# Shorter tail for the last chunk of the gate stage: half-width final tiles, split norm statistics, spread-out results, and retimed K/V stores and attention start

A Trainium2 kernel in Tile, reviewed for correctness before it was run.

## The reference

~~~python
import math
import jax, jax.numpy as jnp
from jax import lax
import numpy as np
D_MODEL = 1024
BATCH = 1
SEQ = 512
DEPTH = 2
DEC_BATCH = 1
DEC_SEQ = 1024
PAST_LEN = 128
N_HEADS = 8
N_KV_HEADS = 2
HEAD_DIM = 64
ATT_WIDTH = N_HEADS * HEAD_DIM
KV_WIDTH = N_KV_HEADS * HEAD_DIM
WINDOW = 128
BLOCK = 128
ROPE_DIM = HEAD_DIM // 4
ROPE_THETA = 500000.0
F_GROUPS = 4
F_GROUP_DIM = 128
F_WIDTH = F_GROUPS * F_GROUP_DIM
PLE_DIM = 256
EPS = 1e-6
SPLITS = [ATT_WIDTH, KV_WIDTH, KV_WIDTH, ATT_WIDTH, F_WIDTH, F_WIDTH, D_MODEL, D_MODEL]
IN_WIDTH = sum(SPLITS)
SPLIT_IDX = list(np.cumsum(SPLITS)[:-1])
kernel_name = "hybrid_window_gqa_fnet_gated_encoder"
def rmsnorm(x, g):
    xf = x.astype(jnp.float32)
    y = xf * lax.rsqrt(jnp.mean(xf * xf, axis=-1, keepdims=True) + EPS)
    return (y * g.astype(jnp.float32)).astype(x.dtype)
def partial_rope(x, pos):
    half = ROPE_DIM // 2
    inv_freq = ROPE_THETA ** (-jnp.arange(0, ROPE_DIM, 2, dtype=jnp.float32) / ROPE_DIM)
    ang = pos.astype(jnp.float32)[:, None] * inv_freq[None, :]
    cos = jnp.cos(ang)[None, :, None, :].astype(x.dtype)
    sin = jnp.sin(ang)[None, :, None, :].astype(x.dtype)
    x1 = x[..., :half]
    x2 = x[..., half:ROPE_DIM]
    return jnp.concatenate([x1 * cos - x2 * sin, x2 * cos + x1 * sin, x[..., ROPE_DIM:]], axis=-1)
def band_attention(q, k, v, sink):
    B, S = q.shape[0], q.shape[1]
    nb = S // BLOCK
    R = N_HEADS // N_KV_HEADS
    qb = q.reshape(B, nb, BLOCK, N_KV_HEADS, R, HEAD_DIM)
    pad = ((0, 0), (BLOCK, BLOCK), (0, 0), (0, 0))
    kp = jnp.pad(k, pad).reshape(B, nb + 2, BLOCK, N_KV_HEADS, HEAD_DIM)
    vp = jnp.pad(v, pad).reshape(B, nb + 2, BLOCK, N_KV_HEADS, HEAD_DIM)
    kw = jnp.concatenate([kp[:, :-2], kp[:, 1:-1], kp[:, 2:]], axis=2)
    vw = jnp.concatenate([vp[:, :-2], vp[:, 1:-1], vp[:, 2:]], axis=2)
    s = jnp.einsum('bnqgrd,bnkgd->bngrqk', qb, kw).astype(jnp.float32) * (1.0 / math.sqrt(HEAD_DIM))
    qi = jnp.arange(BLOCK)[:, None]
    ki = jnp.arange(3 * BLOCK)[None, :]
    rel = ki - BLOCK - qi
    jpos = jnp.arange(nb)[:, None, None] * BLOCK + (ki - BLOCK)[None]
    valid = (jnp.abs(rel)[None] <= WINDOW) & (jpos >= 0) & (jpos < S)
    s = jnp.where(valid[None, :, None, None], s, -1e30)
    sk = sink.astype(jnp.float32).reshape(N_KV_HEADS, R)[None, None, :, :, None, None]
    m = jnp.maximum(jnp.max(s, axis=-1, keepdims=True), sk)
    e = jnp.exp(s - m)
    pr = (e / (jnp.sum(e, axis=-1, keepdims=True) + jnp.exp(sk - m))).astype(v.dtype)
    o = jnp.einsum('bngrqk,bnkgd->bnqgrd', pr, vw)
    return o.reshape(B, S, ATT_WIDTH)
def fourier_mix(u, w_fmix):
    B, S = u.shape[0], u.shape[1]
    ug = u.reshape(B, S, F_GROUPS, F_GROUP_DIM).astype(jnp.float32)
    f = jnp.real(jnp.fft.fft2(ug, axes=(1, 3), norm='ortho')).astype(u.dtype)
    y = jnp.einsum('bsgc,gcd->bsgd', f, w_fmix)
    return y.reshape(B, S, F_WIDTH)
def trunk(x, p, ln1, w_in, sink, w_fmix, w_ao, w_fo, w_out, w_pe, ln_pg, w_pg, ln_f):
    B, S, _ = x.shape
    pos = jnp.arange(S)
    h = x
    for i in range(DEPTH):
        hn = rmsnorm(h, ln1[i])
        z = hn @ w_in[i]
        q, k, v, ga, uf, gf, mga, mgf = jnp.split(z, SPLIT_IDX, axis=-1)
        q = partial_rope(q.reshape(B, S, N_HEADS, HEAD_DIM), pos)
        k = partial_rope(k.reshape(B, S, N_KV_HEADS, HEAD_DIM), pos)
        v = v.reshape(B, S, N_KV_HEADS, HEAD_DIM)
        a = band_attention(q, k, v, sink[i]) * jax.nn.silu(ga)
        f = fourier_mix(uf, w_fmix[i]) * jax.nn.silu(gf)
        merged = jax.nn.sigmoid(mga) * (a @ w_ao[i]) + jax.nn.sigmoid(mgf) * (f @ w_fo[i])
        h = h + merged @ w_out[i]
        gate = jax.nn.sigmoid(rmsnorm(h, ln_pg[i]) @ w_pg[i])
        h = h + (p[i].astype(h.dtype) @ w_pe[i]) * gate
    return rmsnorm(h, ln_f)
def setup_inputs(seed: int = 0) -> dict:
    key = jax.random.key(seed)
    ks = jax.random.split(key, 16)
    f32 = jnp.float32
    nrm = lambda k, shape, scale: jax.random.normal(k, shape, f32) * scale
    return {
        "x_prompt": nrm(ks[0], (BATCH, SEQ, D_MODEL), 1.0),
        "x_sample": nrm(ks[1], (DEC_BATCH, DEC_SEQ, D_MODEL), 1.0),
        "p_prompt": nrm(ks[2], (DEPTH, BATCH, SEQ, PLE_DIM), 1.0),
        "p_sample": nrm(ks[3], (DEPTH, DEC_BATCH, DEC_SEQ, PLE_DIM), 1.0),
        "ln1": 1.0 + nrm(ks[4], (DEPTH, D_MODEL), 0.01),
        "w_in": nrm(ks[5], (DEPTH, D_MODEL, IN_WIDTH), D_MODEL ** -0.5),
        "sink": nrm(ks[6], (DEPTH, N_HEADS), 0.5),
        "w_fmix": nrm(ks[7], (DEPTH, F_GROUPS, F_GROUP_DIM, F_GROUP_DIM), F_GROUP_DIM ** -0.5),
        "w_ao": nrm(ks[8], (DEPTH, ATT_WIDTH, D_MODEL), ATT_WIDTH ** -0.5),
        "w_fo": nrm(ks[9], (DEPTH, F_WIDTH, D_MODEL), F_WIDTH ** -0.5),
        "w_out": nrm(ks[10], (DEPTH, D_MODEL, D_MODEL), 0.5 * D_MODEL ** -0.5),
        "w_pe": nrm(ks[11], (DEPTH, PLE_DIM, D_MODEL), 0.5 * PLE_DIM ** -0.5),
        "ln_pg": 1.0 + nrm(ks[12], (DEPTH, D_MODEL), 0.01),
        "w_pg": nrm(ks[13], (DEPTH, D_MODEL, D_MODEL), D_MODEL ** -0.5),
        "ln_f": 1.0 + nrm(ks[14], (D_MODEL,), 0.01),
    }
def reference(x_prompt, x_sample, p_prompt, p_sample, ln1, w_in, sink, w_fmix, w_ao, w_fo,
              w_out, w_pe, ln_pg, w_pg, ln_f):
    y_prompt = trunk(x_prompt, p_prompt, ln1, w_in, sink, w_fmix, w_ao, w_fo, w_out, w_pe, ln_pg, w_pg, ln_f)
    y_sample = trunk(x_sample, p_sample, ln1, w_in, sink, w_fmix, w_ao, w_fo, w_out, w_pe, ln_pg, w_pg, ln_f)
    return (y_prompt, y_sample)
_drawn_inputs = setup_inputs
def setup_inputs(seed=0):
    import zlib
    import numpy as np
    out = dict(_drawn_inputs(seed))
    spreads = {}
    factors = {'ln1': 8.0, 'sink': 8.0, 'ln_pg': 8.0, 'ln_f': 5.745}
    for name, (base, spread) in spreads.items():
        noise = np.random.default_rng([zlib.crc32(name.encode()), seed]).standard_normal(out[name].shape)
        drawn = base * np.exp(spread * noise) if base else spread * noise
        out[name] = __import__('jax').numpy.asarray(drawn.astype(out[name].dtype))
    for name, factor in factors.items():
        out[name] = (out[name] * factor).astype(out[name].dtype)
    return out
~~~

## The kernel before

This version passed the check below.

Parts that the change does not touch are left out, as marked.

~~~python
import math
from contextlib import ExitStack
import numpy as np
import concourse.bass as bass
import concourse.tile as tile
from concourse import mybir
from concourse._compat import with_exitstack
F32 = mybir.dt.float32
F32R = mybir.dt.float32r
I32 = mybir.dt.int32
AF = mybir.ActivationFunctionType
ALU = mybir.AluOpType
PSUM = bass.MemoryType.PSUM
DRAM = bass.MemoryType.DRAM
P = 128
D = 1024
KD = D // P
DEPTH = 2
T = 512
SEQS = ((0, 512, (0,)), (1, 1024, (1, 2)))
CHUNK_SEQ = (0, 1, 1)
CHUNK_POS = (0, 0, 512)
NCH = 3
EPS = 1e-6
MT_K, MT_V, MT_Q, MT_GA, MT_U, MT_GF, MT_G = 0, 1, 2, 6, 10, 14, 18
NMT = 34
PAIR = (1, 2)
BUFS = dict(act=45, wt=0, scr=16, tiny=12, stat=20)
PS_BUFS = dict(mm=3, sc=2, o=1, misc=2)
@with_exitstack
def trunk(ctx: ExitStack, tc: tile.TileContext, x, p, w_in, w_af, w_out, w_pe, w_pg, w_fm,
          ln, sink, rope, ident, mask, dftc, tab0, tab1, alt, y):
    nc = tc.nc
    V, S, G, PE, SY = nc.vector, nc.scalar, nc.gpsimd, nc.tensor, nc.sync
    cpool = ctx.enter_context(tc.tile_pool(name="const", bufs=1))
    sb = ctx.enter_context(tc.tile_pool(name="sb", bufs=1))
    ps = ctx.enter_context(tc.tile_pool(name="ps", bufs=1, space=PSUM))
    dr = ctx.enter_context(tc.tile_pool(name="dr", bufs=1, space=DRAM))
    count, turn = [0], [0]
    def nm(s):
        count[0] += 1
        return f"{s}{count[0]}"
    def sbt(shape, dt, tag, bufs=None):
        return sb.tile(shape, dt, tag=tag, name=nm(tag), bufs=bufs or BUFS[tag])
    def scr():
        return sbt([P, T], F32, "scr")
    def big(shape, dt=F32):
        return sbt(shape, dt, "act")
    def wt(shape, dt=F32):
        return sbt(shape, dt, "act")
    def pst(tag):
        return ps.tile([P, T], F32, tag=tag, name=nm(tag), bufs=PS_BUFS[tag])
    def any_ps():
        turn[0] += 1
        return pst(("mm", "sc", "mm", "sc", "mm", "o")[turn[0] % 6])
    def mm_ps():
        return pst("mm")
    def dram(shape, name):
        return dr.tile(shape, F32, tag=name, name=name)
    def f(t):
        return t.bitcast(F32)
    def hi_lo(hi, lo, src, lo_eng):
        S.copy(hi, src)
        lo_eng.tensor_tensor(lo, src, f(hi), op=ALU.subtract)
    def halves(src, lo_eng):
        t = big([P, 2, T], F32R)
        hi_lo(t[:, 0, :], t[:, 1, :], src, lo_eng)
        return t
    def mm3_steps(out, ws, xs, each):
        n = len(ws)
        for i, ((wh, wl), (xh, xl)) in enumerate(zip(ws, xs)):
            PE.matmul(out, wh, xh, start=i == 0, stop=False)
            PE.matmul(out, wh, xl, start=False, stop=False)
            PE.matmul(out, wl, xh, start=False, stop=i == n - 1)
            if (i + 1) % each == 0 and i + 1 < n:
                yield
    def mm3(out, ws, xs):
        for _ in mm3_steps(out, ws, xs, len(ws)):
            pass
    ln_sb = cpool.tile([P, 5, KD], F32, tag="ln_sb", name="ln_sb")
    mean_sb = cpool.tile([P, 1], F32, tag="mean_sb", name="mean_sb")
    V.memset(mean_sb, 1.0 / D)
    ident_sb = cpool.tile([P, P], F32, tag="ident_sb", name="ident_sb")
    mask_sb = cpool.tile([P, 3 * P], F32, tag="mask_sb", name="mask_sb")
    sink_sb = cpool.tile([P, DEPTH, 8], F32, tag="sink_sb", name="sink_sb")
    nsink_sb = cpool.tile([P, DEPTH, 8], F32, tag="nsink_sb", name="nsink_sb")
    dftc_sb = cpool.tile([P, 2, 2, P], F32R, tag="dftc_sb", name="dftc_sb")
    alt_sb = cpool.tile([P, 2], F32R, tag="alt_sb", name="alt_sb")
    def late_constants():
        SY.dma_start(mask_sb, mask)
        SY.dma_start(sink_sb, sink.partition_broadcast(P))
        V.tensor_scalar_mul(nsink_sb, sink_sb, -1.0)
        raw = big([P, 2, P])
# ... lines 94 to 98 left out
    H = [dram([KD, P, T], f"h{c}") for c in range(NCH)]
    Q = [dram([P, 8, T], f"q{c}") for c in range(NCH)]
    K = [dram([P, 2, 2, s[1]], f"k{s[0]}") for s in SEQS]
    VV = [dram([s[1] // P, P, 2 * P], f"v{s[0]}") for s in SEQS]
    U = [dram([4, P, s[1]], f"u{s[0]}") for s in SEQS]
    GU = [dram([8, P, T], f"gu{c}") for c in range(NCH)]
    GT = [dram([2 * KD, P, T], f"gt{c}") for c in range(NCH)]
    FX = [dram([P, 8, T], f"fx{c}") for c in range(NCH)]
    CW = dram([P, 2, 2, 4 * P], "cw")
    TAB = [dram([P, 4, 2, s[1] // 512, s[1] // 4], f"tab{s[0]}") for s in SEQS]
    PL = [[dram([KD, P, T], f"pl{l}{c}") for c in range(NCH)] for l in range(DEPTH)]
    class Weights:
        def __init__(self, sources, engs):
            self.sources, self.engs, self.raw, self.w, self.at = sources, engs, {}, {}, 0
        def load(self, i):
            if i < len(self.sources):
                self.raw[i] = wt([P, KD, P])
                for r in (slice(0, 4), slice(4, 8)):
                    SY.dma_start(self.raw[i][:, r], self.sources[i][:, r])
        def split(self, i):
            if i < len(self.sources):
                self.w[i] = []
                for r, eng in zip((slice(0, 4), slice(4, 8)), self.engs[min(i // 24, 2)]):
                    t = wt([P, 2, 4, P], F32R)
                    hi_lo(t[:, 0], t[:, 1], self.raw[i][:, r], eng)
                    self.w[i] += [(t[:, 0, k, :], t[:, 1, k, :]) for k in range(4)]
        def start(self):
# ... lines 126 to 130 left out
            self.split(1)
        def get(self):
            i = self.at
            self.at += 1
# ... lines 135 to 137 left out
    class Pair:
        ORDER = ("A11", "S2", "S1", "S3", "A12", "A22", "S4")
        def __init__(self, sources):
            self.sources, self.a, self.w = sources, {}, {}
        def load(self, p):
# ... lines 143 to 147 left out
        def prepare(self, n):
            for b in range(len(self.w), min(n + 1, 7 * (len(self.sources) // 2))):
# ... lines 150 to 163 left out
                self.w[b] = [(t[:, 0, k, :], t[:, 1, k, :]) for k in range(4)]
        def steps(self, p, x, finish, lead):
            a, b, c = pst("mm"), pst("mm"), pst("mm")
            def product(i, bank, xs, first):
                if i == 2:
                    self.load(p + 1)
# ... lines 170 to 196 left out
            V.tensor_tensor(s1, b, s1, op=ALU.add)
            finish(1, 0, s1, True)
            yield
            yield from product(6, c, "B22", False)
            V.tensor_tensor(q, c, q, op=ALU.add)
            finish(0, 1, q, True)
            yield
    late = []
    def after(n, fn):
        late.append([n, fn])
    def tick():
        due = [e for e in late if e[0] <= 1]
        late[:] = [e for e in late if e[0] > 1]
        for e in late:
            e[0] -= 1
        for _, fn in due:
            fn()
    def store(to, t, steps):
        after(steps, lambda: tc.keep_in_program_order(SY.dma_start(to, t)))
    branch_stores = []
    def store_branch(to, t, steps):
        entry = [to, t]
        branch_stores.append(entry)
        def go():
            if entry[0] is not None:
                tc.keep_in_program_order(SY.dma_start(to, t))
                entry[0] = None
        after(steps, go)
    def store_branches():
        for entry in branch_stores:
            if entry[0] is not None:
                SY.dma_start(*entry)
                entry[0] = None
        branch_stores.clear()
    def split(h, gain, k):
        t = big([P, 2, T], F32R)
        g = ln_sb[:, gain, k : k + 1]
        S.activation(t[:, 0, :], h, AF.Copy, scale=g)
        V.scalar_tensor_tensor(t[:, 1, :], h, g, f(t[:, 0, :]), op0=ALU.mult, op1=ALU.subtract)
        return t[:, 0, :], t[:, 1, :]
    class Norm:
        def __init__(self):
            self.acc = None
        def add(self, h, eng=V):
            if self.acc is None:
                self.acc = scr()
                S.activation(self.acc, h, AF.Square)
            else:
                sq = scr()
                S.activation(sq, h, AF.Square)
                eng.tensor_tensor(self.acc, self.acc, sq, op=ALU.add)
        def stats(self):
            st = pst("misc")
            for j in range(4):
                PE.matmul(st[:, j : j + 1], self.acc[:, j * P : (j + 1) * P], mean_sb, start=True, stop=True)
            v, y, z = (st[:, 4 * j : 4 * j + 4] for j in range(1, 4))
            r = sbt([P, 4], F32, "tiny")
            V.tensor_scalar(v, st[:, 0:4], EPS, None, op0=ALU.add)
            V.tensor_scalar(y.bitcast(I32), v.bitcast(I32), 1, None, op0=ALU.arith_shift_right)
            V.tensor_scalar(r.bitcast(I32), y.bitcast(I32), -1.0, float(0x5F3759DF), op0=ALU.mult, op1=ALU.add)
            for _ in range(3):
                V.tensor_tensor(z, v, r, op=ALU.mult)
                V.scalar_tensor_tensor(z, z, -0.5, r, op0=ALU.mult, op1=ALU.mult)
                V.scalar_tensor_tensor(r, z, 1.5, r, op0=ALU.add, op1=ALU.mult)
            self.r = r
        def scale(self):
            rb_ps, r = pst("misc"), self.r
            for j in range(4):
                PE.transpose(rb_ps[:, j * P : (j + 1) * P], r[:, j : j + 1].to_broadcast([P, P]), ident_sb)
            rb = scr()
            V.tensor_copy(rb, rb_ps)
            return rb
    def normed(h, k, gain, rb):
        V.scalar_tensor_tensor(h, h, ln_sb[:, gain, k : k + 1], rb, op0=ALU.mult, op1=ALU.mult)
    def two(t):
        return t[:, 0, :], t[:, 1, :]
    def pair_parts(x, b11, b12, b21, b22):
        t1, t2 = scr(), scr()
        x["B11"].append(two(halves(b11, V)))
        yield
        V.tensor_tensor(t1, b12, b11, op=ALU.subtract)
        V.tensor_tensor(t2, b22, t1, op=ALU.subtract)
        yield
        x["T2"].append(two(halves(t2, V)))
        yield
        x["T1"].append(two(halves(t1, V)))
        yield
        V.tensor_tensor(b12, b22, b12, op=ALU.subtract)
        x["T3"].append(two(halves(b12, V)))
        yield
        x["B21"].append(two(halves(b21, V)))
        yield
        x["last"] = V.tensor_tensor(b21, b21, t2, op=ALU.subtract).ins
        x["T4"].append(two(halves(b21, V)))
        yield
        x["B22"].append(two(halves(b22, V)))
        yield
    def pinned(h, k, gain, rb):
        tc.keep_in_program_order(V.scalar_tensor_tensor(h, h, ln_sb[:, gain, k : k + 1], rb, op0=ALU.mult, op1=ALU.mult))
    def pair_normed(x, gain, rbs, tile, rows):
        for k in rows:
            hs = [[tile(i, kk) for i in range(2)] for kk in (k, k + 4)]
            for j in range(2):
                for i in range(2):
                    if k < 2:
                        pinned(hs[j][i], k + 4 * j, gain, rbs[i])
                    else:
                        with tc.issue_after(x["last"]):
                            normed(hs[j][i], k + 4 * j, gain, rbs[i])
                yield
            yield from pair_parts(x, hs[0][0], hs[0][1], hs[1][0], hs[1][1])
    class Projection:
        def __init__(self, l, chunks):
            self.rope = {}
            for i in range(2):
                for c in chunks:
                    self.rope[c, i] = big([P, 2, T])
                    at = slice(CHUNK_POS[c], CHUNK_POS[c] + T)
                    SY.dma_start(self.rope[c, i], rope[i, :, :, at].rearrange("i p t -> p i t"))
        def roped(self, out, c, i):
            a, b = scr(), scr()
            V.tensor_tensor(a, out, self.rope[c, i][:, 0, :], op=ALU.mult)
            V.stream_shuffle(b, out, [j ^ 8 if i else j ^ 1 for j in range(32)])
            G.tensor_tensor(b, b, self.rope[c, i][:, 1, :], op=ALU.mult)
            V.tensor_tensor(a, a, b, op=ALU.add)
            return halves(a, V)
        def transposed(self, a, c):
            s, pos = CHUNK_SEQ[c], CHUNK_POS[c]
            tp = pst("misc")
            for j in range(4):
                PE.transpose(tp[:, j * P : (j + 1) * P], a[:, j * P : (j + 1) * P], ident_sb)
            t = big([P, 4, 4, 64], F32R)
            tv = tp.rearrange("p (j h d) -> p j h d", j=4, h=2)
            S.copy(t[:, :, 0:4:3, :], tv)
            V.tensor_tensor(t[:, :, 1:3, :], tv, f(t[:, :, 0:4:3, :]), op=ALU.subtract)
            store(VV[s][pos // P : pos // P + 4].rearrange("j p d -> p j d"),
                  f(t).rearrange("p j h d -> p j (h d)"), 3)
        def finish(self, m, c, out, in_sbuf):
            s, pos = CHUNK_SEQ[c], CHUNK_POS[c]
            def copied():
                if in_sbuf:
                    return out
                a = scr()
                S.copy(a, out)
                return a
            if m == MT_K:
                t = self.roped(out, c, 0)
                for r in (0, 64):
                    for kv in range(2):
                        store(K[s][r : r + 64, kv, :, pos : pos + T], f(t)[64 * kv : 64 * kv + 64], 6)
            elif m == MT_V:
                a = copied()
                after(2, lambda: self.transposed(a, c))
            elif m < MT_GA:
                t = self.roped(out, c, 1) if m == MT_Q else halves(out, V)
                for i in range(2):
                    r = 64 * i + 16 * (m - MT_Q)
                    store(Q[c][r : r + 16].rearrange("d h t -> (d h) t"), f(t)[:, i, :], 6)
            elif MT_U <= m < MT_GF:
                store(U[s][m - MT_U, :, pos : pos + T], copied(), 3)
            elif m < MT_G:
                b = scr()
                S.activation(b, out, AF.Tanh, scale=0.5)
                V.scalar_tensor_tensor(b, b, 1.0, out, op0=ALU.add, op1=ALU.mult)
                store(GU[c][m - MT_GA if m < MT_U else 4 + m - MT_GF], b, 4)
            else:
                a = out if in_sbuf else scr()
                S.activation(a, out, AF.Tanh, scale=0.5)
                store(GT[c][m - MT_G], a, 4)
    def first_prompt(parts):
        us, n = [], Norm()
        for k in range(0, KD, 2):
            us.append(big([P, 2, T]))
            SY.dma_start(us[-1], x[0, k : k + 2].rearrange("k p t -> p k t"))
        yield
        for k in range(KD):
            n.add(us[k // 2][:, k % 2, :], V)
            yield
        n.stats()
        yield
        yield from prompt_normed(parts, 0, n, us)
    def prompt_normed(parts, l, n, hs):
        if l:
            n.stats()
            yield
            yield
        rb = n.scale()
        yield
        for k in range(KD):
            h = hs[k // 2][:, k % 2, :]
            normed(h, k, l, rb)
            parts.append(two(halves(h, V)))
            yield
    def project_prompt(l, parts, ws, following):
        p = Projection(l, (0,))
        for m in range(NMT):
            if m >= NMT - 3:
                next(following, None)
            w, out = ws.get(), mm_ps()
            for _ in mm3_steps(out, w, parts, 2):
                tick()
                yield
            tick()
            p.finish(m, 0, out, False)
            yield
    def project_pair(l, x, ws, following):
        p = Projection(l, PAIR)
        for m in range(0, NMT, 2):
            for n, _ in enumerate(ws.steps(m // 2, x, lambda i, j, out, sb: p.finish(m + i, PAIR[j], out, sb),
# ... lines 406 to 409 left out
                yield
    def mixed(c, tiles, parts):
        ts = []
        store_branches()
# ... lines 414 to 422 left out
    def merge(l, chunks, parts, ws, bank, groups):
        last = l == DEPTH - 1
        merged = {c: [] for c in chunks}
        outs, gates = {c: [] for c in chunks}, {c: [] for c in chunks}
        for m in range(KD):
            w = ws.get()
            for c in chunks:
                ga, gf = scr(), scr()
                SY.dma_start(ga, GT[c][2 * m])
                SY.dma_start(gf, GT[c][2 * m + 1])
                ao, fo = bank(), bank()
                mm3(ao, w[:4], parts[c][:4])
                tick()
                yield
                mm3(fo, w[4:], parts[c][4:])
                V.scalar_tensor_tensor(ga, ga, 1.0, ao, op0=ALU.add, op1=ALU.mult)
                V.scalar_tensor_tensor(gf, gf, 1.0, fo, op0=ALU.add, op1=ALU.mult)
                if len(chunks) == 1:
                    V.tensor_tensor(gf, ga, gf, op=ALU.add)
                    outs[c].append(two(halves(gf, V)))
# ... lines 443 to 446 left out
                yield
        if len(chunks) > 1:
            for c in chunks:
                outs[c] = [two(halves(merged[c][k // 2][:, k % 2, :], V)) for k in range(KD)]
        hs, norm, rb = {c: [] for c in chunks}, {c: Norm() for c in chunks}, {}
        for m in range(KD):
            w = ws.get()
            for c in chunks:
                out = bank()
                old = scr()
                SY.dma_start(old, x[c, m] if l == 0 else H[c][m])
                yield from mm3_steps(out, w, outs[c], 4)
                tick()
                if m % 2 == 0:
                    hs[c].append(big([P, 2, T]))
                h = hs[c][-1][:, m % 2, :]
                V.scalar_tensor_tensor(h, out, 0.25, old, op0=ALU.mult, op1=ALU.add)
                norm[c].add(h)
                if len(chunks) == 1:
                    gates[c].append(split(h, 2 + l, m))
                yield
        if len(chunks) == 1:
            parts = gates
        else:
            parts = {c: [split(hs[c][k // 2][:, k % 2, :], 2 + l, k) for k in range(KD)] for c in chunks}
        norm2, norm = norm, {c: Norm() for c in chunks}
        def finish(m, c, out):
            if m == 0:
                rb[c] = norm2[c].scale()
            pl, a = scr(), scr()
            SY.dma_start(pl, PL[l][c][m])
            V.tensor_tensor(a, out, rb[c], op=ALU.mult)
            S.activation(a, a, AF.Tanh, scale=0.5)
            V.scalar_tensor_tensor(a, a, 1.0, pl, op0=ALU.add, op1=ALU.mult)
            h = hs[c][m // 2][:, m % 2, :]
            V.scalar_tensor_tensor(h, a, 0.5, h, op0=ALU.mult, op1=ALU.add)
            norm[c].add(h, V if m > 3 else G)
            if not last:
                store(H[c][m], h, 2)
        def result(c):
            r = norm[c].scale()
            for m in range(KD):
                o, h, g = scr(), hs[c][m // 2][:, m % 2, :], ln_sb[:, 4, m : m + 1]
                if m % 3 == 2:
                    S.activation(h, h, AF.Copy, scale=g)
                    G.tensor_tensor(o, h, r, op=ALU.mult)
                else:
                    V.scalar_tensor_tensor(o, h, g, r, op0=ALU.mult, op1=ALU.mult)
                SY.dma_start(y[c, m], o)
        for group in groups:
            for m in range(KD):
                w = ws.get()
                for c in group:
                    out = bank()
                    yield from mm3_steps(out, w, parts[c], 4)
                    tick()
                    if m == 0:
                        norm2[c].stats()
                        after(min(2, len(group)), lambda c=c, out=out: finish(0, c, out))
                    else:
                        finish(m, c, out)
                    yield
            if last:
                for c in group:
                    after(1, norm[c].stats)
                    after(4, lambda c=c: result(c))
        done.append((hs, norm))
    def embed(l):
        def load(c):
            raw = big([P, 2, T])
            SY.dma_start(raw, p[l, c].rearrange("k p t -> p k t"))
            return raw
        ws, raws = {}, [big([P, 2, T]) for _ in range(2)]
        raws_p = [big([P, 2, T])]
        for k in range(2):
            SY.dma_start(raws[k][:, 0, :], w_pe[l, k, :, 0:T])
            SY.dma_start(raws_p[0][:, k, :], p[l, 0, k])
        for k in range(2):
            SY.dma_start(raws[k][:, 1, :], w_pe[l, k, :, T:])
        if l == 0:
            SY.dma_start(ln_sb, ln)
            SY.dma_start(ident_sb, ident)
        raws_p.append(load(1))
        yield
        ts = []
        for i in range(2):
            for k in range(2):
                ws[k, i] = halves(raws[k][:, i, :], V)
                if i == 0:
                    ts.append(halves(raws_p[0][:, k, :], V))
        yield
        for c in range(NCH):
            parts = [two(t) for t in ts]
            if c + 2 < NCH:
                raws_p.append(load(c + 2))
            yield
            for m in range(KD):
                if m == 4 and c + 1 < NCH:
                    ts = [halves(raws_p[c + 1][:, k, :], V) for k in range(2)]
                o = slice(m % 4 * P, m % 4 * P + P)
                out = any_ps() if l == 0 else pst("mm")
                mm3(out, [(ws[k, m // 4][:, 0, o], ws[k, m // 4][:, 1, o]) for k in range(2)], parts)
                a = scr()
                S.copy(a, out)
                S.dma_start(PL[l][c][m], a)
                yield
    def attention(l, chunks, slim):
        units = [(c, b, kv) for c in chunks for b in range(4) for kv in range(2)]
        blocks = {}
        lo, up = slice(0, 64), slice(64, 128)
        def window(c, b):
            qb, n_blocks = CHUNK_POS[c] // P + b, SEQS[CHUNK_SEQ[c]][1] // P
            return qb, max(qb - 1, 0), min(qb + 2, n_blocks)
        def load(u):
            c, b, kv = units[u]
            s, (qb, k0, k1) = CHUNK_SEQ[c], window(c, b)
            if kv == 0:
                blocks[c, b] = {}
            q = sbt([P, 4, P], F32R, "scr")
# ... lines 566 to 573 left out
        def scores(u):
            c, b, kv = units[u]
            qb, k0, k1 = window(c, b)
            W = (k1 - k0) * P
# ... lines 578 to 581 left out
            for i in range(4):
# ... lines 583 to 590 left out
                probs.append(pr)
                V.tensor_tensor_reduce(out=pr[:, :W], in0=sc[:, :W], in1=msk, scale=-0.125,
                                       scalar=nsink_sb[:, l, head : head + 1],
                                       op0=ALU.add, op1=ALU.min, accum_out=nmx[:, e])
                S.activation(pr, pr, AF.Exp, bias=nmx[:, e], scale=-1.0, accum_out=rs[:, e])
                if i % 2:
                    yield
            V.reciprocal(rd, rs)
            for i, pr in enumerate(probs):
                S.activation(pr[:, :W], pr[:, :W], AF.Copy, scale=rd[:, i : i + 1])
            blocks[c, b][kv]["probs"] = probs
        def values(u):
            c, b, kv = units[u]
            _, k0, k1 = window(c, b)
            nk, vw, probs = k1 - k0, blocks[c, b]["vw"], blocks[c, b][kv]["probs"]
            o = pst("o")
            if kv == 0:
                gate, a2 = scr(), scr()
                SY.dma_start(gate.rearrange("p (i t) -> p i t", i=4),
                             GU[c][0:4, :, b * P : (b + 1) * P].rearrange("i p t -> p i t"))
                blocks[c, b].update(gate=gate, a2=a2)
            gate, a2 = blocks[c, b]["gate"], blocks[c, b]["a2"]
            ts = []
            for kt in range(nk + 1):
                if kt < nk:
                    tp = pst("misc")
                    for i in range(4):
                        PE.transpose(tp[:, i * P : (i + 1) * P], probs[i][:, kt * P : (kt + 1) * P], ident_sb)
                    ts.append(halves(tp, V))
                    yield
                if kt:
                    for j in range(2):
                        PE.matmul(o, vw[:, kt - 1, kv * P : (kv + 1) * P], ts[kt - 1][:, j, :],
                                  start=kt == 1 and j == 0, stop=kt == nk and j == 1)
                    yield
            yield
            a, (main, rest) = scr(), ((lo, up), (up, lo))[kv]
            S.copy(a[main, :], o[rest, :])
            V.tensor_tensor(a2[main, :], o[main, :], a[main, :], op=ALU.add)
            if kv == 1:
                yield
                G.tensor_tensor(a2, a2, gate, op=ALU.mult)
                store_branch(FX[c][:, 0:4, b * P : (b + 1) * P], a2.rearrange("p (i t) -> p i t", i=4), 2)
        load(0)
        yield
        if slim:
            for u in range(len(units)):
                yield from scores(u)
                if u + 1 < len(units):
                    load(u + 1)
                for _ in range(4):
                    yield
                yield from values(u)
            return
        for u in range(len(units)):
            if u + 1 < len(units):
                load(u + 1)
            yield from scores(u)
            if u:
                yield from values(u - 1)
        yield
        yield from values(len(units) - 1)
    def fourier(l, s):
        n_tok, chunks = SEQS[s][1], SEQS[s][2]
        half, quart = n_tok // 2, n_tok // 4
        n = n_tok // 512
        norm, tabs = 1.0 / math.sqrt(n_tok * P), (tab0, tab1)
        def tile(shape, dt=F32):
            return sbt(shape, dt, "scr" if s == 0 else "act")
        def load(g):
            u = tile([P, n_tok])
            SY.dma_start(u, U[s][g])
            return u
        def fold(u):
            uf = tile([P, 2, half])
            G.tensor_tensor(uf[:, 0, 1:half], u[:, 1:half], u[:, n_tok - 1 : half : -1], op=ALU.add)
            V.tensor_tensor(uf[:, 1, 1:half], u[:, 1:half], u[:, n_tok - 1 : half : -1], op=ALU.subtract)
# ... lines 668 to 670 left out
            for i in range(2):
                t = tile([P, 2, half], F32R)
                hi_lo(t[:, 0, :], t[:, 1, :], uf[:, i, :], V)
                us.append((t[:, 0, :], t[:, 1, :]))
            um = sbt([P, 2, 2], F32R, "tiny")
            S.copy(um[:, 0, :], u[:, half : half + 2])
            V.tensor_tensor(um[:, 1, :], u[:, half : half + 2], f(um[:, 0, :]), op=ALU.subtract)
            return us, um
        cw = [big([P, 2, 4 * P], F32R) for _ in range(2)]
        if s == 0:
            wraw = scr()
            SY.dma_start(wraw.rearrange("p (g d) -> p g d", g=4), w_fm[l])
        else:
# ... lines 684 to 714 left out
        for g in range(4):
# ... lines 716 to 795 left out
            yield
    def chain(*gens):
        for g in gens:
            yield from g
# ... lines 800 to 815 left out
    done = []
    def first_pair(xs):
        us, ns = {}, [Norm(), Norm()]
        for k in range(0, KD, 2):
# ... lines 820 to 828 left out
        yield from pair_scaled(xs, 0, ns, lambda i, k: us[i, k])
    def pair_scaled(xs, l, ns, tile):
        for n in ns:
            n.stats()
        yield
        rbs.extend(n.scale() for n in ns)
        yield
        tiles.append(tile)
    def pair_made(xs, l, rows):
        yield from pair_normed(xs, l, rbs, tiles[-1], rows)
    def streams(l):
        last = l == DEPTH - 1
        tail = [w_af[l, m] for m in range(KD)] + [w_out[l, m] for m in range(KD)]
        gate = [w_pg[l, m] for m in range(KD)]
        return tail + gate + tail + (gate + gate if last else gate)
    def w_ins(l):
        return [w_in[l, m] for m in range(NMT)]
    parts, tiles, rbs = [], [], []
    ws = Weights(w_ins(0), ((V, V),) * 3)
    def opening():
        first, weights = first_prompt(parts), ws.start()
        next(first)
        next(weights)
        late_constants()
        yield
        for n, _ in enumerate(first):
            if n == 12:
                next(weights, None)
            yield
    run(embed(0), [(opening(), 1, 0.7)])
    for l in range(DEPTH):
        last = l == DEPTH - 1
        xs = {n: [] for n in ("B11", "T2", "T1", "T3", "B21", "T4", "B22")}
        rbs.clear()
        if l == 0:
            make = first_pair(xs)
        else:
            make = pair_scaled(xs, l, [norm[c] for c in PAIR], lambda i, k: hs[PAIR[i]][k // 2][:, k % 2, :])
        pairs = Pair(w_ins(l))
        def first_weights():
            pairs.load(0)
            yield
            pairs.prepare(0)
            yield
            pairs.prepare(1)
        run(project_prompt(l, parts, ws, first_weights()), [
            (make, 8 if l == 0 else 10, 0.7 if l == 0 else 0.35),
            (pair_made(xs, l, range(2)), 24, 1.0),
            (chain(attention(l, (0,), False), fourier(l, 0), pair_made(xs, l, range(2, 3))), 4 * MT_U + 4, 2.1),
        ])
        for _ in pair_made(xs, l, range(3, 4)):
            pass
        ws = Weights(streams(l) + ([] if last else w_ins(l + 1)), ((V, V), (G, G), (V, V)))
        fx = {c: [] for c in range(NCH)}
        run(project_pair(l, xs, pairs, ws.start()), [
            (chain(attention(l, PAIR, True), mixed(0, range(8), fx)), 14 * 5, 1.4),
        ])
        pe = iter(()) if last else embed(l + 1)
        run(merge(l, (0,), fx, ws, mm_ps, ((0,),)), [
            (chain(fourier(l, 1), mixed(1, range(8), fx), (next(pe, None) for _ in range(2)), mixed(2, range(8), fx)),
             1, 1.9),
        ])
        hs, norm = done.pop()
        parts = []
        aux = []
        if not last:
            aux = [(prompt_normed(parts, l + 1, norm[0], hs[0]), 2 * 2 * KD, 0.4)]
            run(pe, [])
        run(merge(l, PAIR, fx, ws, any_ps, ((1,), (2,)) if last else (PAIR,)), aux)
        hs, norm = done.pop()
    while late:
        tick()
def _constants():
    f32 = np.float32
    inv = (f32(500000.0) ** (-np.arange(0, 16, 2, dtype=f32) / f32(16))).astype(f32)
    ang = np.arange(1024, dtype=f32)[:, None] * inv[None, :]
    cos, sin = np.cos(ang.astype(np.float64)).T, np.sin(ang.astype(np.float64)).T
    rope = np.zeros((2, 2, P, 1024), np.float64)
    rope[:, 0] = 1.0
    for r in range(16):
        sign = 1.0 if r % 2 else -1.0
        for rows, j in (((r, 64 + r), 0), (slice(8 * r, 8 * r + 8), 1)):
            rope[j, 0, rows], rope[j, 1, rows] = cos[r // 2], sign * sin[r // 2]
    i = np.arange(P)
    mask = np.zeros((P, 3, P), f32)
    mask[:, 0] = np.where(i[None, :] >= i[:, None], 0.0, -1e30)
    mask[:, 2] = np.where(i[None, :] <= i[:, None], 0.0, -1e30)
    def cs(a, n, scale):
        a = a % n
        w = 2.0 * np.pi * a / n
        c = np.where((4 * a) % n == 0, np.round(np.cos(w)), np.cos(w))
        s = np.where((4 * a) % n == 0, np.round(np.sin(w)), np.sin(w))
        return c * scale, s * scale
    dftc = np.stack(cs(np.outer(i, i), P, 1.0), 1).astype(f32)
    def table(n_tok):
        n, quart = n_tok // 512, n_tok // 4
        out = np.zeros((P, 4, n, quart), np.float64)
        scale = 1.0 / math.sqrt(n_tok * P)
        for par in range(2):
            for t in range(n):
                j = 2 * (t * P + i) + par
                out[:, par, t] = cs(np.outer(j, np.arange(quart)), n_tok, scale)[0]
                out[:, 2 + par, t] = cs(np.outer(j, np.arange(1, quart + 1)), n_tok, scale)[1]
        return out.astype(f32)
    alt = np.stack([np.where(i % 2 == 0, 1.0, -1.0), np.zeros(P)], 1)
# ... lines 934 to 949 left out
def kernel(**inputs):
# ... lines 951 to 953 left out
    cols, perm = _columns()
    def chunks(prompt, sample):
        t = np.concatenate([prompt, sample], axis=-2)
        t = t.reshape(*t.shape[:-2], NCH, T, t.shape[-1] // P, P)
# ... lines 958 to 975 left out
    for name, v in arrays.items():
        args[name] = nc.dram_tensor(f"in_{name}", v.shape, mybir.dt.from_np(v.dtype), kind="ExternalInput").ap()
    args["y"] = nc.dram_tensor("out_y", (NCH, KD, P, T), F32, kind="ExternalOutput").ap()
# ... lines 979 to 985 left out
~~~

## The change

The change shortens the end of the kernel and smooths the starts of its phases. In the last layer the final two output tiles of the last chunk are computed in two 256-token halves. This lets the norm statistics, the broadcast and the output stores of the first half overlap the second half's work, with the final square fed straight to the statistics matmul. Norm statistics become a generator so that their vector steps can be interleaved. The last chunk's gate scale is prepared early, result tiles are spread over ticks, the first two prompt gate products are evacuated to SBUF, and K/V stores and the pair attention start are retimed.

~~~diff
--- before.py
+++ after.py
@@ -20,8 +20,11 @@
 SEQS = ((0, 512, (0,)), (1, 1024, (1, 2)))
 CHUNK_SEQ = (0, 1, 1)
 CHUNK_POS = (0, 0, 512)
 NCH = 3
+HT = T // 2
+LAST = 2
+NF = 4
 EPS = 1e-6
 MT_K, MT_V, MT_Q, MT_GA, MT_U, MT_GF, MT_G = 0, 1, 2, 6, 10, 14, 18
 NMT = 34
 PAIR = (1, 2)
@@ -65,12 +68,12 @@
     def halves(src, lo_eng):
         t = big([P, 2, T], F32R)
         hi_lo(t[:, 0, :], t[:, 1, :], src, lo_eng)
         return t
-    def mm3_steps(out, ws, xs, each):
+    def mm3_steps(out, ws, xs, each, keep=lambda i: i):
         n = len(ws)
         for i, ((wh, wl), (xh, xl)) in enumerate(zip(ws, xs)):
-            PE.matmul(out, wh, xh, start=i == 0, stop=False)
+            keep(PE.matmul(out, wh, xh, start=i == 0, stop=False))
             PE.matmul(out, wh, xl, start=False, stop=False)
             PE.matmul(out, wl, xh, start=False, stop=i == n - 1)
             if (i + 1) % each == 0 and i + 1 < n:
                 yield
@@ -245,25 +248,31 @@
                 sq = scr()
                 S.activation(sq, h, AF.Square)
                 eng.tensor_tensor(self.acc, self.acc, sq, op=ALU.add)
         def stats(self):
-            st = pst("misc")
-            for j in range(4):
-                PE.matmul(st[:, j : j + 1], self.acc[:, j * P : (j + 1) * P], mean_sb, start=True, stop=True)
-            v, y, z = (st[:, 4 * j : 4 * j + 4] for j in range(1, 4))
-            r = sbt([P, 4], F32, "tiny")
-            V.tensor_scalar(v, st[:, 0:4], EPS, None, op0=ALU.add)
-            V.tensor_scalar(y.bitcast(I32), v.bitcast(I32), 1, None, op0=ALU.arith_shift_right)
-            V.tensor_scalar(r.bitcast(I32), y.bitcast(I32), -1.0, float(0x5F3759DF), op0=ALU.mult, op1=ALU.add)
+            for _ in self.stats_steps(range(4)):
+                pass
+        def stats_steps(self, js, rest=None, keep=lambda i: i):
+            st, n = pst("misc"), len(js)
+            for i, j in enumerate(js):
+                PE.matmul(st[:, i : i + 1], self.acc[:, j * P : (j + 1) * P], mean_sb, start=True, stop=rest is None)
+                if rest is not None:
+                    PE.matmul(st[:, i : i + 1], rest[:, i * P : (i + 1) * P], mean_sb, start=False, stop=True)
+            v, y, z = (st[:, 4 * j : 4 * j + n] for j in range(1, 4))
+            self.r = r = sbt([P, n], F32, "tiny")
+            yield keep(V.tensor_scalar(v, st[:, 0:n], EPS, None, op0=ALU.add))
+            yield keep(V.tensor_scalar(y.bitcast(I32), v.bitcast(I32), 1, None, op0=ALU.arith_shift_right))
+            yield keep(V.tensor_scalar(r.bitcast(I32), y.bitcast(I32), -1.0, float(0x5F3759DF), op0=ALU.mult, op1=ALU.add))
             for _ in range(3):
-                V.tensor_tensor(z, v, r, op=ALU.mult)
-                V.scalar_tensor_tensor(z, z, -0.5, r, op0=ALU.mult, op1=ALU.mult)
-                V.scalar_tensor_tensor(r, z, 1.5, r, op0=ALU.add, op1=ALU.mult)
-            self.r = r
+                yield keep(V.tensor_tensor(z, v, r, op=ALU.mult))
+                yield keep(V.scalar_tensor_tensor(z, z, -0.5, r, op0=ALU.mult, op1=ALU.mult))
+                yield keep(V.scalar_tensor_tensor(r, z, 1.5, r, op0=ALU.add, op1=ALU.mult))
+        def scale_ps(self, rb_ps, n=4):
+            for j in range(n):
+                PE.transpose(rb_ps[:, j * P : (j + 1) * P], self.r[:, j : j + 1].to_broadcast([P, P]), ident_sb)
         def scale(self):
-            rb_ps, r = pst("misc"), self.r
-            for j in range(4):
-                PE.transpose(rb_ps[:, j * P : (j + 1) * P], r[:, j : j + 1].to_broadcast([P, P]), ident_sb)
+            rb_ps = pst("misc")
+            self.scale_ps(rb_ps)
             rb = scr()
             V.tensor_copy(rb, rb_ps)
             return rb
     def normed(h, k, gain, rb):
@@ -329,9 +338,9 @@
             tv = tp.rearrange("p (j h d) -> p j h d", j=4, h=2)
             S.copy(t[:, :, 0:4:3, :], tv)
             V.tensor_tensor(t[:, :, 1:3, :], tv, f(t[:, :, 0:4:3, :]), op=ALU.subtract)
             store(VV[s][pos // P : pos // P + 4].rearrange("j p d -> p j d"),
-                  f(t).rearrange("p j h d -> p j (h d)"), 3)
+                  f(t).rearrange("p j h d -> p j (h d)"), 10)
         def finish(self, m, c, out, in_sbuf):
             s, pos = CHUNK_SEQ[c], CHUNK_POS[c]
             def copied():
                 if in_sbuf:
@@ -342,9 +351,9 @@
             if m == MT_K:
                 t = self.roped(out, c, 0)
                 for r in (0, 64):
                     for kv in range(2):
-                        store(K[s][r : r + 64, kv, :, pos : pos + T], f(t)[64 * kv : 64 * kv + 64], 6)
+                        store(K[s][r : r + 64, kv, :, pos : pos + T], f(t)[64 * kv : 64 * kv + 64], 10)
             elif m == MT_V:
                 a = copied()
                 after(2, lambda: self.transposed(a, c))
             elif m < MT_GA:
@@ -469,12 +478,12 @@
             parts = gates
         else:
             parts = {c: [split(hs[c][k // 2][:, k % 2, :], 2 + l, k) for k in range(KD)] for c in chunks}
         norm2, norm = norm, {c: Norm() for c in chunks}
-        def finish(m, c, out):
-            if m == 0:
+        def finish(m, c, out, in_sbuf=False):
+            if c not in rb:
                 rb[c] = norm2[c].scale()
-            pl, a = scr(), scr()
+            pl, a = scr(), out if in_sbuf else scr()
             SY.dma_start(pl, PL[l][c][m])
             V.tensor_tensor(a, out, rb[c], op=ALU.mult)
             S.activation(a, a, AF.Tanh, scale=0.5)
             V.scalar_tensor_tensor(a, a, 1.0, pl, op0=ALU.add, op1=ALU.mult)
@@ -485,32 +494,124 @@
                 store(H[c][m], h, 2)
         def result(c):
             r = norm[c].scale()
             for m in range(KD):
-                o, h, g = scr(), hs[c][m // 2][:, m % 2, :], ln_sb[:, 4, m : m + 1]
-                if m % 3 == 2:
-                    S.activation(h, h, AF.Copy, scale=g)
-                    G.tensor_tensor(o, h, r, op=ALU.mult)
-                else:
-                    V.scalar_tensor_tensor(o, h, g, r, op0=ALU.mult, op1=ALU.mult)
-                SY.dma_start(y[c, m], o)
+                after(1 + m // 2, lambda m=m: result_tile(c, m, r))
+        def result_tile(c, m, r):
+            o, h, g = scr(), hs[c][m // 2][:, m % 2, :], ln_sb[:, 4, m : m + 1]
+            if m % 3 == 2:
+                S.activation(h, h, AF.Copy, scale=g)
+                G.tensor_tensor(o, h, r, op=ALU.mult)
+            else:
+                V.scalar_tensor_tensor(o, h, g, r, op0=ALU.mult, op1=ALU.mult)
+            SY.dma_start(y[c, m], o)
+        keep = tc.keep_in_program_order
+        class Half:
+            def __init__(self, c, i):
+                self.c, self.i, self.at = c, i, slice(i * HT, (i + 1) * HT)
+            def tile(self, m, out, pl):
+                c, ts = self.c, self.at
+                a, h = scr()[:, :HT], hs[c][m // 2][:, m % 2, ts]
+                yield keep(V.tensor_tensor(a, out[:, :HT], rb[c][:, ts], op=ALU.mult))
+                S.activation(a, a, AF.Tanh, scale=0.5)
+                yield keep(V.scalar_tensor_tensor(a, a, 1.0, pl[:, ts], op0=ALU.add, op1=ALU.mult))
+                yield keep(V.scalar_tensor_tensor(h, a, 0.5, h, op0=ALU.mult, op1=ALU.add))
+                self.sq = scr()[:, :HT]
+                S.activation(self.sq, h, AF.Square)
+                if m + 1 < KD:
+                    acc = norm[c].acc[:, ts]
+                    yield keep(V.tensor_tensor(acc, acc, self.sq, op=ALU.add))
+            def stats(self):
+                n = norm[self.c]
+                yield from n.stats_steps(range(2 * self.i, 2 * self.i + 2), self.sq, keep)
+                self.rb = any_ps()
+                n.scale_ps(self.rb, 2)
+            def results(self, helped):
+                c, ts = self.c, self.at
+                if helped:
+                    r = scr()[:, :HT]
+                    S.copy(r, self.rb[:, :HT])
+                for m in range(KD):
+                    if m % 2 == 0:
+                        o = scr().rearrange("p (k t) -> p k t", k=2)
+                    h, g = hs[c][m // 2][:, m % 2, ts], ln_sb[:, 4, m : m + 1]
+                    if helped and m % 4 == 3:
+                        S.activation(h, h, AF.Copy, scale=g)
+                        G.tensor_tensor(o[:, m % 2, :], h, r, op=ALU.mult)
+                    else:
+                        keep(V.scalar_tensor_tensor(o[:, m % 2, :], h, g, self.rb[:, :HT], op0=ALU.mult, op1=ALU.mult))
+                    if m % 2:
+                        SY.dma_start(y[c, m - 1 : m + 1, :, ts].rearrange("k p t -> p k t"), o)
+                    yield
+        def last_tiles(c, m0):
+            w, pl, (a, b) = {}, {}, [Half(c, i) for i in range(2)]
+            for m in range(m0, KD):
+                w[m], pl[m] = ws.get(), scr()
+                SY.dma_start(pl[m], PL[l][c][m])
+            def product(h, m, between=None):
+                out = any_ps()
+                steps = mm3_steps(out[:, :HT], w[m], [(x[:, h.at], y[:, h.at]) for x, y in parts[c]], 2, keep)
+                next(steps)
+                if between is not None:
+                    next(between)
+                for _ in steps:
+                    pass
+                return h.tile(m, out, pl[m])
+            def steps(g, n=99):
+                for _ in range(n):
+                    next(g, None)
+            for m in range(m0, KD):
+                steps(product(a, m))
+                tick()
+                yield
+            while late:
+                tick()
+            for m in range(m0, KD - 1):
+                steps(product(b, m))
+                yield
+            sa = a.stats()
+            t = product(b, KD - 1, sa)
+            steps(sa, 7)
+            steps(t, 1)
+            steps(sa)
+            steps(t)
+            ra, rb2 = a.results(False), b.stats()
+            steps(ra, NF)
+            steps(rb2)
+            steps(ra)
+            steps(b.results(True))
+            yield
         for group in groups:
-            for m in range(KD):
+            end = KD - LAST if last and group == groups[-1] and len(groups) > 1 else KD
+            for m in range(end):
                 w = ws.get()
                 for c in group:
                     out = bank()
                     yield from mm3_steps(out, w, parts[c], 4)
                     tick()
-                    if m == 0:
+                    early = len(chunks) == 1 and m < 2
+                    if early:
+                        a = scr()
+                        S.copy(a, out)
+                        out = a
+                    if m == 0 and c not in rb:
                         norm2[c].stats()
-                        after(min(2, len(group)), lambda c=c, out=out: finish(0, c, out))
+                        after(2 if early else len(group), lambda c=c, out=out, early=early: finish(0, c, out, early))
+                    elif early:
+                        after(2 - m, lambda c=c, out=out, m=m: finish(m, c, out, True))
                     else:
                         finish(m, c, out)
+                    if m == 4 and last and group != groups[-1]:
+                        n = groups[-1][0]
+                        norm2[n].stats()
+                        after(2, lambda n=n: rb.update({n: norm2[n].scale()}))
                     yield
-            if last:
+            if end < KD:
+                yield from last_tiles(group[0], end)
+            elif last:
                 for c in group:
                     after(1, norm[c].stats)
-                    after(4, lambda c=c: result(c))
+                    after(3, lambda c=c: result(c))
         done.append((hs, norm))
     def embed(l):
         def load(c):
             raw = big([P, 2, T])
@@ -637,9 +738,9 @@
             for u in range(len(units)):
                 yield from scores(u)
                 if u + 1 < len(units):
                     load(u + 1)
-                for _ in range(4):
+                for _ in range(4 if u else 8):
                     yield
                 yield from values(u)
             return
         for u in range(len(units)):
@@ -880,9 +981,9 @@
             pass
         ws = Weights(streams(l) + ([] if last else w_ins(l + 1)), ((V, V), (G, G), (V, V)))
         fx = {c: [] for c in range(NCH)}
         run(project_pair(l, xs, pairs, ws.start()), [
-            (chain(attention(l, PAIR, True), mixed(0, range(8), fx)), 14 * 5, 1.4),
+            (chain(attention(l, PAIR, True), mixed(0, range(8), fx)), 14 * 5 - 3, 1.4),
         ])
         pe = iter(()) if last else embed(l + 1)
         run(merge(l, (0,), fx, ws, mm_ps, ((0,),)), [
             (chain(fourier(l, 1), mixed(1, range(8), fx), (next(pe, None) for _ in range(2)), mixed(2, range(8), fx)),
~~~

## The check

The check is the build for the chip, then a run in the instruction-level simulator with its race detector on. The run must end, and the outputs must be finite and agree with the reference within bounds. The ways it can end:

A. it passes
B. a data race: two accesses to the same memory (SBUF, PSUM or DRAM) that nothing orders, a PSUM bank conflict among them
C. a semaphore race: a wait that different increments can meet, or an increment or clear that is not ordered with a wait and can change what the wait sees
D. deadlock or hang: instructions wait on each other for ever, whether the build finds the cycle, the simulator stops, or the run times out
E. NaN or inf turns up in an output or on the way
F. wrong values: finite, but they differ from the reference by more than the check allows
G. a read of memory that was never written or still holds another tile's data, or an access out of bounds
H. the build refuses the kernel: no space, an operand or instruction that the hardware rules do not allow, or a check of the builder such as low-precision accumulation
I. the chip stops the program with an error

## The review, before the run

**Deferred stores against DRAM loads (highest risk).** Tile orders a load after a store only if the store was emitted first, and `store` defers emission.
- Prompt: each `m` makes four ticks. K finishes at tick 4 and is stored at 14. V finishes at 8, is transposed at 10 and stored at 20. Attention starts at step `4 * MT_U + 4` = 44. Safe.
- Pair: taking 14 steps per pair with one tick each (those lines are hidden), K and V go out by about step 26 and Q by about 48. `load(0)` moves from step 70 to 67. Safe.
- The gate load in `values(0)` needs the stores of GU tiles m=8 and 9. Before, it was call 8 from start 70 at rate 1.4, six steps, index 75. Now `4 if u else 8` makes it call 12 from start 67, nine steps, index 75. The position is unchanged.

**Early finishes.** In the prompt merge, `finish(0)` is queued with 2 after the m=0 tick and `finish(1)` with 1 after the m=1 tick. Both fire at the m=2 tick in list order, so `rb[c]` exists before tile 1 uses it. `out` and `early` are bound as lambda defaults. The in-place multiply on `a` is elementwise.

**Early scale for chunk 2.** It is queued at m=4 with 2 and fires at m=6 of group `(1,)`. At m=0 of the next group, `c not in rb` is false and `finish` runs directly. Safe.

**Statistics.** With `rest`, each column runs `start=True, stop=False` and then `start=False, stop=True` before the next column starts. A later start clears bits in the bank but not finished data. `rest[:, i * P...]` uses the local index while `acc` uses the global `j`, which is correct. `acc` holds tiles 0 to 6 and `self.sq` holds tile 7. `a.sq` is complete before `next(between)`, and `b.stats()` reads `self.sq` only when first stepped, after `steps(t)`. `norm[c].r` is shared by both halves, but `steps(sa)` emits the transposes before `rb2` begins.

**Weights and coverage.** Six plus two `ws.get()` calls consume the eight gate weights. Chunk 2 writes all eight tiles in both halves. Chunk 1's result tiles drain at the ticks for m=3 to 6, and chunk 0's drain in the next merge.

**Slots in code order.**
- `scr`: last-tile phase holds `r` of chunk 1, `rb[2]`, `acc`, two `pl`, `a`, `sq` and the `o` of two result tiles, about nine of 16. The earlier attention unit holds no gate pair, below its steady state.
- `act`: pair K/V tiles peak at four, as before, and mostly leave before the first Q tiles arrive at about step 23.
- PSUM: `out` of the last product is read by `steps(t, 1)` before `self.rb` is taken. The two `rb` banks are consecutive in the rotation, never both the single `o` slot. `misc` needs at most two.
- `keep` only pins code order, which these counts show is feasible.

**Shapes and uninitialised reads.** `out[:, :HT]`, `a`, `sq` and `rb[:, :HT]` are read only where written. `o` is filled in both halves before its DMA, and its destination view is [P, 2, 256]. The `x, y` in `product` are comprehension-local, so the output `y` is intact. GpSimd reads only the SBUF copy `r`.

**Least trusted place.** In `results(True)`, `S.copy(r, self.rb[:, :HT])` and the first vector `scalar_tensor_tensor` both read one PSUM bank with no data dependency between them. The Trainium skill's PSUM page counts two engines reading the same bank and quadrant as a collision. Tile serialises any same-bank pair of two engines within a tensor, so the vector read should wait for the copy. If it covered only pairs with a write, this would be a bank conflict. The next doubt is the unseen tick rate in `project_pair`: at half rate, about eight K/V/Q tiles would overlap in `act`.

Numerics change only in where the last square is added.

Chances: A 80, B 6, C 1, D 5, E 1, F 2, G 2, H 2, I 1.
Forecast: A

## The result

The version passed the check. It also gave the right result on a Trainium2 chip.

## Which parts matter

Each of these was run through the same check:

- the change without its part at lines 489 to 512 (from `o, h, g = scr(), hs[c][m // 2][:, m % 2, :], ln_sb[:, 4, m : m + 1]`) of the kernel before: passed the check

## Why

The version passed the check and gave the right result on a chip. The change without the gate-stage hunk, from the old result loop to the end of the group loop, passed as well. So the retimed stores, the new attention start and the generator form of the statistics (without `rest`) also hold with the old tail. No failing variant is shown. The slips named below are read from the code and not run.

**Statistics with a second operand.** In `stats_steps` each column is opened with `start=True, stop=rest is None` and closed by the `rest` matmul before the next column opens. All columns share one bank. The Trainium skill's PSUM page says a start clears the written-bits of the whole bank in the quadrants it writes, but not the data. A finished column therefore keeps its sum. With two separate loops, first all `acc` matmuls and then all `rest` matmuls, the start of column 1 would clear column 0's bits. The `rest` product would then overwrite column 0 and lose tiles 0 to 6.

**Which squares are counted.** Tiles 0 to 5 enter `acc` through `finish`. Tile 6 enters through the `m + 1 < KD` branch, half by half. Tile 7 stays in `self.sq` and is passed as `rest`. The index differs on purpose: `acc` takes `j`, and the 256-wide `rest` takes `i`. Using `j` for `rest` in the second half would slice past its end.

**One `self.r` for two halves.** Both halves use `norm[c]`, and `stats_steps` rebinds `self.r` before its first yield. `steps(sa)` exhausts the first half, its `scale_ps` included, before `rb2` is stepped. Had `rb2` been stepped before the first half's `scale_ps`, that `scale_ps` would have read the second half's `r`.

**Deferred prompt finishes.** Tile 0 is queued with 2 after the tick of m=0, and tile 1 with `2 - m`, that is 1, after the tick of m=1. Both fire at the tick of m=2 in list order, so `rb[c]` exists for tile 1. Each lambda binds its own `out`.

**Early scale of chunk 2.** It is queued with 2 at m=4 of group `(1,)` and fires at m=6. At m=0 of the next group `c not in rb` is false, and `finish` runs at once with `rb[2]` present.

**Results of chunk 1.** `norm[c].stats` fires at the tick of m=0 of chunk 2's group, and `result` at m=2. Its tiles, queued with 1 to 4, go out at m=3 to 6. `while late: tick()` would empty anything left before the second half starts.

**Stores before loads in DRAM.** The order Tile keeps follows the emission order, and `store` defers emission. In the prompt phase each `m` makes four ticks: K is stored at tick 14 and V at tick 20, against an attention start at step 44. In the pair phase the gate load of `values(0)` moves from call 8 after step 70 to call 12 after step 67. At rate 1.4 both fall in step 75, if `run` works as the review reads it and the left-out lines of `scores` hold no yield. With the earlier start but without `8` in place of `4`, the load would come about three steps sooner, closer behind the chunk 1 stores of GU tiles 2 and 3.

**Two engines on one PSUM bank.** In `results(True)`, `S.copy(r, self.rb[:, :HT])` and the vector reads use the same bank. Tile serialises same-bank pairs of two engines within a tensor. No race was reported.

The evidence does not settle the true margins. `run`, most of `Pair.steps` and parts of the attention unit are left out, so the step count of the gate load and the peaks of `act` and `misc` rest on the pass and not on a count.

## On a chip

The check counts a PSUM bank conflict as a race and reported none, but a simulator pass is no measurement of whether two engines touch one PSUM bank and quadrant in the same cycle on silicon; the Trainium skill's PSUM page says this raises an error status and mostly gives wrong data to colliding readers. Here the chip run gave the right result, so no collision spoiled the output of that run, but nothing shown tells how much timing margin there was.

## The review in hindsight

The forecast was right. The deciding steps were the tick counts of the deferred calls and the order inside `stats_steps`, "each column runs `start=True, stop=False` and then `start=False, stop=True` before the next column starts".

The least trusted place, the scalar copy and the vector read of `self.rb`, was named with the correct reason why it should hold, and the pass agrees.

One sentence claims more than was counted: "`keep` only pins code order, which these counts show is feasible". The slot counts covered the last-tile phase and a few neighbours. "`misc` needs at most two" was stated without a count. The pair-phase figures depend on tick and rate code that is left out, which the review said for the K, V and Q stores and for the `act` pool but not for the gate load: it wrote "The position is unchanged" as if the meaning of the rate were known. The last gate stores of m=8 and 9 come due by about step 74 under its own assumption, and the printed end of `Pair.steps` puts chunk 1's, which this load needs, at least one product sooner, so a margin of so few steps deserved to be written out.

## What to carry to other kernels

When stores or finishes are deferred by a tick count, count the tick at which each fires and compare it with the step at which the matching load is emitted, because the order of emission decides the dependency. When several accumulation columns share a PSUM bank, check that each column's last matmul comes before the next column's start, since a start clears the written-bits of the whole bank in the quadrants it writes. When two interleaved generators share an attribute, check that the first has made its last use before the second rebinds it.
